# A change to a kernel

A Trainium2 kernel in raw Bass. Each change is traced through the code before it is run; then its result is given, and at the end why.

## The inputs

From the reference program:

~~~python
D_MODEL = 2048
BATCH = 1
SEQ = 256
DEPTH = 2
CHUNK = 64
N_MIXERS = 4
HEAD_DIM = 128
MIX_HEADS = D_MODEL // HEAD_DIM
DIFF_QK_DIM = HEAD_DIM // 2
Q_BLOCK = 128
N_BUCKETS = 32
BUCKET_MAX_DIST = 128
GMLP_WIDTH = D_MODEL
GMLP_BLOCK = 128
GMLP_GROUPS = MIX_HEADS
SWA_WINDOW = 128
SWA_WINDOW_CHUNKS = SWA_WINDOW // CHUNK
SWA_KV_HEADS = MIX_HEADS // 4
SSM_WIDTH = D_MODEL // 2
SSM_GROUP = 16
SSM_GROUPS = SSM_WIDTH // SSM_GROUP
SSM_STATE = 64
MEM_LEN = 256
MEM_HEADS = 4
MEM_WIDTH = MEM_HEADS * HEAD_DIM
FFN_HIDDEN = ((8 * D_MODEL // 3 + 255) // 256) * 256
A_PROJ = 2 * MIX_HEADS * 2 * DIFF_QK_DIM + MIX_HEADS * HEAD_DIM
A_OUT = MIX_HEADS * HEAD_DIM
B_PROJ = 2 * GMLP_WIDTH
B_OUT = GMLP_WIDTH
C_PROJ = (MIX_HEADS + 2 * SWA_KV_HEADS) * HEAD_DIM
C_OUT = MIX_HEADS * HEAD_DIM
D_PROJ = SSM_WIDTH
D_OUT = SSM_WIDTH
EPS = 1e-6
kernel_name = 'hybrid_chunk_causal_trunk'
~~~

The reference program's inputs, by name, type and shape:

~~~text
x: float32 [1, 256, 2048]
mem: float32 [1, 256, 2048]
rel_bias: float32 [32, 16]
norm_mix_g: float32 [2, 2048]
norm_mem_g: float32 [2, 2048]
norm_ffn_g: float32 [2, 2048]
mem_w_kv: float32 [2, 2048, 1024]
mem_q_norm_g: float32 [2, 128]
mem_k_norm_g: float32 [2, 128]
ffn_w_gate: float32 [2, 2048, 5632]
ffn_w_up: float32 [2, 2048, 5632]
ffn_w_down: float32 [2, 5632, 2048]
a_w_in: float32 [1, 2048, 6656]
a_w_out: float32 [1, 2560, 2048]
a_q_norm_g: float32 [1, 64]
a_k_norm_g: float32 [1, 64]
a_lambda_q1: float32 [1, 64]
a_lambda_k1: float32 [1, 64]
a_lambda_q2: float32 [1, 64]
a_lambda_k2: float32 [1, 64]
a_subln_g: float32 [1, 128]
b_w_in: float32 [1, 2048, 4608]
b_w_out: float32 [1, 2560, 2048]
b_ln_g: float32 [1, 2048]
b_ln_b: float32 [1, 2048]
b_w_s: float32 [1, 16, 128, 128]
b_b_s: float32 [1, 16, 128]
c_w_in: float32 [0, 2048, 3584]
c_w_out: float32 [0, 2560, 2048]
c_q_norm_g: float32 [0, 128]
c_k_norm_g: float32 [0, 128]
c_sinks: float32 [0, 16]
d_w_in: float32 [0, 2048, 1536]
d_w_out: float32 [0, 1536, 2048]
d_lambda_re: float32 [0, 64, 64]
d_lambda_im: float32 [0, 64, 64]
d_log_dt: float32 [0, 64]
d_B_re: float32 [0, 64, 64, 16]
d_B_im: float32 [0, 64, 64, 16]
d_C_re: float32 [0, 64, 16, 64]
d_C_im: float32 [0, 64, 16, 64]
d_D: float32 [0, 64, 16]
d_glu_w: float32 [0, 1024, 2048]
d_glu_b: float32 [0, 2048]
~~~

## The kernel

This version passes the check below. Parts that the changes do not touch are left out, as marked.

~~~python
import collections
import math
from contextlib import ExitStack
import numpy as np
import concourse.bass as bass
from concourse import mybir
F32 = mybir.dt.float32
F32R = mybir.dt.float32r
ALU = mybir.AluOpType
ACT = mybir.ActivationFunctionType
AX = mybir.AxisListType
P = 128
D = 2048
SEQ = 256
TOK = SEQ // P
MEM = 256
BLOCK = 512
KT = D // P
HEADS = 16
HD = 128
QK = 64
MEM_HEADS = 4
FFN = 5632
FT = FFN // P
OT = (D + MEM_HEADS * HD) // P
CHUNK_KT = 2
RING = 4
QT = D // BLOCK
HPB = BLOCK // HD
# ... lines 30 to 36 left out
IN_CHUNKS = KT // CHUNK_KT
OUT_CHUNKS = OT // CHUNK_KT
DOWN_CHUNKS = FT // CHUNK_KT
PAIRS = FFN // BLOCK
# ... lines 41 to 62 left out
END_SUM_T = (END_SUM[1] + 1, END_SUM[1] + 3)
AHEAD = 3
HOOK = 4
# ... lines 66 to 94 stand in the diff
    return KEPT_AT[layer].index(at - after) + layer * len(KEPT_AT[0])
MIX_PLACE = {2: 2, 4: 0, 6: 1, 3: 3}
MIX_ORDER = ((2, 4, 3, 6), (2, 4, 6))
MIX_SPLIT = ((4, 3, 6, 2), (4, 6, 2))
# ... lines 99 to 101 left out
PAIR_CHUNKS = 2 * IN_CHUNKS
TAIL_UNITS = 4
DOWN = (Plan(DOWN_CHUNKS, (4, 6, 8, 11, 13, 15, 18, 20)), Plan(DOWN_CHUNKS, (5, 7, 10, 12, 15, 17), TAIL_UNITS))
OUT = (Plan(OUT_CHUNKS, (5, 8)), Plan(OUT_CHUNKS, (5, 8)))
# ... lines 106 to 108 left out
MIX_MAKE, MIX_HIGH, MIX_LOW = 6, 5, 4
GATE_UP_HIGH, GATE_UP_LOW = ((1, 3, 6, 8), (4, 7, 9)), ((2, 4, 7, 9), (5, 8, 10))
# ... lines 111 to 124 left out
def unit_steps(at, count, every, transpose_at, output_at):
    def unit(offset):
# ... lines 127 to 151 left out
class Tally:
    def __init__(self):
        self.n = collections.Counter()
    def add(self, name, by=1):
        self.n[name] += by
    def at(self, name, more=0):
        return self.n[name] + more
def trunk(nc, x, mem, rel_bias, norm_mix_g, norm_mem_g, norm_ffn_g, mem_w_kv, mem_q_norm_g,
# ... lines 160 to 163 left out
    with ctx:
        sem = lambda name: ctx.enter_context(nc.semaphore(name))
        sb = lambda name, shape, dt=F32: ctx.enter_context(nc.sbuf_tensor(name, shape, dt))
# ... lines 167 to 266 left out
        aT_lo = sb("aT_lo", [P, FT, SEQ], F32R)
        aT_hi = sb("aT_hi", [P, FT, SEQ], F32R)
        def four_tiles(tensor, k):
            return tensor[:, k:k + 2 * HPB, :].rearrange("p (s a) q -> p s (a q)", a=2)
        gate_up_sums = [(four_tiles(aT_hi, k), four_tiles(aT_lo, k), sum_raw[i])
                        for i, k in enumerate((FT - 2 * HPB, FT - 4 * HPB))]
        gate_up_sums.append((x_hi[:, :, :], x_lo[:, :, :], x_raw))
# ... lines 274 to 294 stand in the diff
                     for plan, other in zip(DOWN, (in_stream[0], in_hidden))]
        out_sums = [(out_hi[i][:, :, :], out_lo[i][:, :, :], out_raw[i]) for i in range(2)]
        out_sets = [[out_sums[i % 2] for i in range(len(plan.sevens))] for plan in OUT]
        raw_tiles = raw[:, :, :, :].rearrange("p r a n -> p (r a) n")
        oT_lo = aT_lo[:, 0:OT, :]
        oT_hi = aT_hi[:, FT - OT:FT, :]
        xqT = (xq_a, xq_b)
        e_diff = e_buf[:, :, :, :].rearrange("p u c k -> p (u c k)")[:, 0:2 * DIFF_WIDTH].rearrange("p (i k) -> p i k", i=2)
        mem_T = ((aT_hi[:, 0:KT, :], aT_lo[:, OT:OT + KT, :]),
                 (aT_hi[:, FT - OT:FT - OT + KT, :], aT_lo[:, 0:KT, :]))
# ... lines 305 to 340 left out
        step = sem("step")
# ... lines 342 to 359 left out
        sums_used = sem("sums_used")
# ... lines 361 to 368 left out
        x_spilled = sem("x_spilled")
# ... lines 370 to 380 left out
        def wait(engine, sem, value):
            if value > 0:
                engine.wait_ge(sem, value)
# ... lines 384 to 408 left out
        def layer_steps(layer, b, cross_step, diff_step):
            if b in ((2, 3), (3, 4))[layer]:
                return (lambda c: cross_step(IN_CHUNKS * (b - 2 - layer) + c)) if cross_step else None, CROSS_HOOK
            if layer == 0 and b >= 4:
                group, third = divmod(b - 4, 3)
                return (lambda c: diff_step(group, IN_CHUNKS * third + c)), DIFF_HOOKS[third]
# ... lines 415 to 422 left out
        DOWN_LAST = ("stream", 2 * QT - 1)
        kept_uses, uses = [], 0
# ... lines 425 to 433 stand in the diff
        @block.sync
        def _(sp):
            tally = Tally()
            def load(w, k0, first_col):
                ring_turn, slot = ring_place(tally)
                if ring_turn > 0:
                    sp.wait_ge(chunk_split, tally.at("chunk", 1 - RING))
                sp.dma_start(raw[:, slot], w[:, k0:k0 + CHUNK_KT, first_col:first_col + BLOCK]
                             ).then_inc(raw_loaded[slot], 16)
                tally.add("chunk")
            def ktiles(w):
                return w.rearrange("(k p) n -> p k n", p=P)
            def load_block(w, b, chunks, steps=None):
                for c in chunks:
                    load(ktiles(w), c * CHUNK_KT, b * BLOCK)
                    if steps is not None:
                        steps(c)
            x_t = x[0].rearrange("(t p) n -> p t n", p=P)
            def kept_transfers(layer, at):
                for i, (after, w) in enumerate(zip(KEPT_LOADS, (ffn_w_gate, ffn_w_up))):
                    n = kept_step(layer, at, after)
                    if n is not None:
                        if i == 0 and n == 0:
                            sp.wait_ge(pow_asked, GIVEN[N_MIX0])
                        elif i == 0 and n == len(KEPT_AT[0]):
                            sp.wait_ge(x_spilled, 16 * 2 * QT)
# ... lines 460 to 466 stand in the diff
                    stored = (high_stored, low_stored)[half]
                    for i, after in enumerate(places):
                        n = kept_step(layer, at, after)
                        if n is not None:
                            sp.wait_ge(ready, n + 1)
                            part = slice(2 * i, 2 * i + 2)
                            sp.dma_start(kept_dram[n, half, :, part, :], tile[:, part, :].bitcast(F32)).then_inc(stored, 16)
                if 0 <= at - X_AGAIN[layer] < QT:
                    j = at - X_AGAIN[layer]
                    for stored in (high_stored, low_stored):
                        sp.wait_ge(stored, 32 * sum(len(steps) for steps in KEPT_AT[:layer + 1]))
                    if layer == 0:
                        sp.dma_start(x_res[:, :, columns(j)], x_t[:, :, columns(j)]).then_inc(x_loaded[j], 16)
# ... lines 480 to 489 stand in the diff
                    half, tile = divmod(i, 4)
                    sp.dma_start((x_hi, x_lo)[half][:, tile, :].bitcast(F32), kept_dram[n, half, :, tile, :]).then_inc(kept_fetched, 16)
            mem_t = mem[0].rearrange("(t p) n -> p t n", p=P)
            def load_memory(i):
                part = slice(i * CHUNK_KT * P, (i + 1) * CHUNK_KT * P)
                sp.dma_start(side[:, :, part], mem_t[:, :, part]).then_inc(mem_loaded[i], 16)
# ... lines 496 to 505 left out
            for i in range(2):
                part = slice(i * QK, (i + 1) * QK)
                sp.dma_start(table[ROW_AQ:ROW_AQ + 1, part], a_q_norm_g).then_inc(table_loaded, 16)
                sp.dma_start(table[ROW_AK:ROW_AK + 1, part], a_k_norm_g).then_inc(table_loaded, 16)
# ... lines 510 to 538 left out
        def _(pe):
# ... lines 540 to 543 left out
            def product(side_T, outs, c, order, first, last_one, ready=(), token_first=False):
                hi, lo = side_T
                _, slot = ring_place(tally)
                pe.wait_ge(chunk_split, tally.at("chunk", 1))
                if c in ready:
                    pe.wait_ge(T_free, tally.at("t"))
                steps = [(a, t) for a in range(CHUNK_KT) for t in range(TOK)]
# ... lines 551 to 564 left out
            def memory_product(c):
# ... lines 566 to 569 left out
                def high_low(side, weights, i):
                    part = slice(i * width, (i + 1) * width)
# ... lines 572 to 580 left out
                for i in range(parts):
                    if i < parts - 1:
                        pe.wait_ge(first_hi, 1)
                    else:
                        pe.wait_ge(hi_ready, tally.at("chunk", 1))
# ... lines 586 to 589 left out
                pe.wait_ge(chunk_split, tally.at("chunk", 1))
# ... lines 591 to 594 left out
            def transpose4(tile, loaded=None):
# ... lines 596 to 600 left out
                wait(pe, T_free, tally.at("t"))
                wait(pe, s_free, asked["diff_scores"])
                wait(pe, exp_done, asked["cross_scores"])
                wait(pe, at_copied, asked["transposed"])
# ... lines 605 to 613 left out
            def spatial_weights(j):
                pe.wait_ge(ws_loaded, 16)
                wait(pe, T_free, tally.at("t"))
                wait(pe, exp_done, asked["cross_scores"])
                wait(pe, at_copied, asked["transposed"])
# ... lines 619 to 640 left out
            def mix(j):
# ... lines 642 to 645 left out
                wait(pe, T_free, tally.at("t"))
# ... lines 647 to 672 left out
            def seven_first(side_T, unit, adds, sums, first, last_one):
                hi, lo = side_T
                _, slot = ring_place(tally)
                pe.wait_ge(chunk_split, tally.at("chunk", 1))
# ... lines 677 to 681 left out
            def seven_second(side_T, unit, place, weights, adds, sums, first, last_one, kept=False):
                hi, lo = side_T
                _, slot = ring_place(tally)
                pe.wait_ge(chunk_split, tally.at("chunk", 1))
# ... lines 686 to 690 left out
                if kept:
                    tally.add("kept")
                    pe.wait_ge(kept_fetched, 16 * len(KEPT_FETCHES) * tally.at("kept"))
                else:
                    tally.add("made")
                    pe.wait_ge(sums_split, tally.at("made"))
# ... lines 697 to 702 left out
                last.then_inc(sums_used, 1)
            def run_pair(pair, plan, side_T, weights, banks, events, fresh=False, end=False, order=None, split=None, extra_mix=False):
                order = order or range(plan.units)
                adds, sums = pair_banks(pair, *banks)
                wait(pe, y0_copied, tally.at("partial"))
                wait(pe, partial_made, tally.at("partial"))
                t_banks[0] = sums[2]
                for c, (u, g) in enumerate(plan.seq):
                    for event in events.get(c, ()):
                        after(*event)
                    if c in plan.first:
                        i = plan.first.index(c)
                        if split is not None:
                            pe.wait_ge(mixes_split, tally.at("mix", split.index(u) + 1))
                        elif fresh:
                            tally.add("mix", 2 if i == 1 and extra_mix else 1)
                            pe.wait_ge(mixes_split, tally.at("mix"))
                        seven_first(side_T, order[u], adds, sums, i == 0, i == len(plan.sevens) - 1)
# ... lines 721 to 727 stand in the diff
                        if plan is GATE_UP_FIRST and c == len(plan.seq) - 1:
                            tally.add("mix", len(split))
                            pe.wait_ge(mixes_split, tally.at("mix"))
                        product(side_T, (adds[g], adds[2 + g]), u, order, u == 0, u == plan.units - 1,
                                token_first=(end and c == len(plan.seq) - 1))
                t_banks[0] = T_BANKS
            def cross_scores(layer, n):
                h0, t = CROSS_UNITS[n]
                u = FIRST_UNIT[f"cross {layer}"] + n
                wait(pe, T_free, tally.at("t"))
                wait(pe, exp_done, u)
# ... lines 739 to 744 left out
            def cross_transpose(layer, n):
                u = FIRST_UNIT[f"cross {layer}"] + n
                pe.wait_ge(exp_done, u + 1)
                wait(pe, T_free, tally.at("t"))
                wait(pe, at_copied, u)
# ... lines 750 to 775 left out
            def diff_scores(n):
                wait(pe, T_free, tally.at("t"))
                wait(pe, s_free, n)
                pe.wait_ge(at_copied, FIRST_UNIT["diff"] + n)
                group = n // HPB
                for t, first, keys in DIFF_PARTS:
                    for i in range(2):
                        part = slice(i * QK, (i + 1) * QK)
# ... lines 784 to 788 left out
            def diff_transpose(n):
                u = FIRST_UNIT["diff"] + n
                pe.wait_ge(probs, n + 1)
                wait(pe, T_free, tally.at("t"))
                wait(pe, at_copied, u)
# ... lines 794 to 824 left out
            stream_T = (hT_hi, hT_lo)
# ... lines 826 to 830 left out
            def memory_piece(i):
                pe.wait_ge(mem_loaded[i], 16)
                wait(pe, T_free, i - 1)
                wait(pe, memory_kept, i - 1)
# ... lines 835 to 871 left out
            for layer, blocks in enumerate((A_BLOCKS, B_BLOCKS)):
                for b, (kind, j, _) in enumerate(blocks):
                    steps, hook = layer_steps(layer, b, lambda at: cross_step(layer, at), diff_step)
# ... lines 875 to 877 left out
                if layer == 0:
# ... lines 879 to 887 left out
                    wait(pe, s_free, HEADS)
# ... lines 889 to 899 left out
                    banks = (2 * parity[0], 2 * (parity[0] ^ 1))
                    events = {HOOK: [("stream", 3)]}
                else:
                    banks = (2 * parity[0], 2 * (parity[0] ^ 1))
                    run_pair(PAIRS + 1, OUT[0], mixer_T, out_sets[0], banks, {HOOK: [("mix", QT - 1)], HOOK + 2: [("gated", QT - 1)]},
                             fresh=True, order=OUT_ORDER)
# ... lines 906 to 915 stand in the diff
                              DOWN_DONE_T: [("collected", 0), ("stream", 2)]}
                else:
                    events = {DOWN_NEXT: [("final", 1)]}
                run_pair(PAIRS + 1, DOWN[1], hidden_T, down_sums[1], banks, events, fresh=True, end=(layer == 1))
# ... lines 920 to 922 left out
        def _(act):
            tally = Tally()
            def splits(count, tiles=CHUNK_KT):
                for _ in range(count):
                    ring_turn, slot = ring_place(tally)
                    act.wait_ge(raw_loaded[slot], ring_turn * 16 + 16)
                    if ring_turn > 0:
                        act.wait_ge(chunk_used, tally.at("chunk", 1 - RING))
                    nc.scalar.activation(w_hi[:, slot, 0:tiles], raw[:, slot, 0:tiles], ACT.Copy).then_inc(hi_ready, 1)
                    tally.add("chunk")
            def high_sums(weights):
                act.wait_ge(weights_summed, tally.at("made", 1))
                nc.scalar.activation(weights[0], weights[2][:, :, :], ACT.Copy).then_inc(sums_hi, 1)
                tally.add("made")
            def high_mix(place, made=1):
                act.wait_ge(mixes_made, tally.at("mix", made))
# ... lines 939 to 943 left out
            def block_banks():
                base = 2 * parity[0]
                parity[0] ^= 1
                act.wait_ge(chunk_used, tally.at("chunk", -AHEAD - 1))
                return base
            def scrap_free():
                wait(act, transposed, tally.at("t"))
                wait(act, sums, tally.at("sums"))
# ... lines 952 to 986 left out
            def stage1(kind, j, untransposed=0):
# ... lines 988 to 999 left out
                elif kind in ("spatial", "gated"):
                    base = block_banks()
                    if kind == "gated":
                        wait(act, y_ready, tally.at("y"))
# ... lines 1004 to 1075 left out
            def run_pair(pair, plan, weights, banks, events, mixes=None, end=False, early=(), made=None, layer=None):
                split = MIX_SPLIT[layer] if layer is not None else None
                _, sums = pair_banks(pair, *banks)
                t_banks[0] = sums[2]
                for c in range(len(plan.seq)):
                    ahead = c + AHEAD
                    if c in early:
                        for event in events.get(c, ()):
                            event()
                    if ahead in plan.second:
# ... lines 1086 to 1092 stand in the diff
                    if c not in early:
                        for event in events.get(c, ()):
                            event()
                    if mixes is not None and c in mixes:
                        i = mixes.index(c)
                        if pair < PAIRS:
                            high_mix(MIX_PLACE[split[i]], MIX_ORDER[layer].index(split[i]) + 1 - i)
                        else:
                            high_mix(i % 2, made[i] if made else 1)
                    if plan.sevens and c == plan.second[-1]:
                        act.wait_ge(chunk_used, tally.at("chunk", -RING))
                        nc.scalar.activation(partial[:, 0, :], bank[sums[0]][:, :], ACT.Copy).then_inc(y0_copied, 1)
                        tally.add("partial")
                t_banks[0] = T_BANKS
            def copy_T(u, width):
                act.wait_ge(at_done, u + 1)
                wait(act, o_done, u - 1)
                nc.scalar.activation(at_T[:, u % 2, 0:width], bank[AT_BANK][:, 0:width], ACT.Copy).then_inc(at_copied, 1)
            def cross_step(layer, at):
                s, tr, _ = cross_steps(at)
                if s is not None:
# ... lines 1114 to 1116 left out
                    wait(act, at_done, u - 1 if layer == 0 else max(u - 1, FIRST_UNIT["cross 1"]))
# ... lines 1118 to 1218 left out
            def spill(j):
                act.dma_start(x_dram[:, :, columns(j)], x_res[:, :, columns(j)]).then_inc(x_spilled, 16)
# ... lines 1221 to 1234 left out
            for layer, blocks in enumerate((A_BLOCKS, B_BLOCKS)):
                for b, (kind, j, _) in enumerate(blocks):
                    steps, hook = layer_steps(layer, b, lambda at: cross_step(layer, at), diff_step)
                    previous += outputs_due(layer, b)
                    if layer == 0 and b == 0:
                        steps = bias_in_cross
                    run_block(previous, IN_CHUNKS, steps=steps, hook=hook, kept=(layer, b * IN_CHUNKS))
                    previous = [(kind, j)]
                if layer == 0:
                    previous += [("outputs", QT - 2)]
                    run_block(previous, 2 * OUT_EARLY, hook=HOOK + 1,
                              steps=lambda at: diff_step(QT - 1, at, tail_steps), kept=(0, len(blocks) * IN_CHUNKS))
# ... lines 1247 to 1250 left out
                    banks = (2 * (parity[0] ^ 1), 2 * parity[0])
                    events = {0: [lambda: stage1("stream", 3)], HOOK: [lambda: stage2("stream", 3)]}
                else:
                    banks = (2 * (parity[0] ^ 1), 2 * parity[0])
                    mixes = [tuple(c - OUT_HIGH for c in plan.first) for plan in OUT]
                    events = {0: [lambda: stage1("gated", QT - 1)], HOOK + 2: [lambda: stage2("gated", QT - 1)]}
                    run_pair(PAIRS + 1, OUT[0], out_sets[0], banks, events, mixes[0], made=OUT_MADE[0])
# ... lines 1258 to 1261 left out
                    run_pair(PAIRS, OUT[1], out_sets[1], banks, events, mixes[1], made=OUT_MADE[1])
                    events = {1: [lambda: stage1("stream", first + 2)], 2: [lambda: stage1("stream", first + 3, untransposed=1)],
                              OUT_HOOKS[0]: [lambda: stage2("stream", first + 2)], OUT_HOOKS[1]: [lambda: stage2("stream", first + 3)]}
                def fetch(j):
                    if j == 0:
                        act.wait_ge(x_spilled, 16 * QT * (1, 3)[layer])
                        act.wait_ge(sums_used, tally.at("seven"))
# ... lines 1269 to 1280 stand in the diff
                for j, c in enumerate(FETCH):
                    events.setdefault(c, []).append(lambda j=j: fetch(j))
                run_pair(PAIRS, DOWN[0], down_sums[0], banks, events, mixes[0])
# ... lines 1284 to 1289 left out
                run_pair(PAIRS + 1, DOWN[1], down_sums[1], banks, events, mixes[1], end=(layer == 1))
# ... lines 1291 to 1297 left out
        def _(dve):
# ... lines 1299 to 1303 left out
            def splits(count, tiles=CHUNK_KT):
                for _ in range(count):
                    _, slot = ring_place(tally)
                    dve.wait_ge(hi_ready, tally.at("chunk", 1))
                    nc.vector.tensor_tensor(w_lo[:, slot, 0:tiles], raw[:, slot, 0:tiles], w_hi[:, slot, 0:tiles].bitcast(F32),
                                            ALU.subtract).then_inc(chunk_split, 1)
                    tally.add("chunk")
            sets_used = []
# ... lines 1312 to 1316 left out
                return nc.vector.tensor_tensor(total[:, 3, :], tiles[:, b11, :], total[:, 2, :], ALU.subtract)
            def sum_weights(weights):
# ... lines 1319 to 1325 stand in the diff
                n = kept_step(layer, at, KEPT_SUM)
                if n is not None:
                    dve.wait_ge(kept_loaded, 32 * (n + 1))
                    wait(dve, low_stored, 32 * n)
                    sums_of(x_raw, kept_raw, 0).then_inc(kept_summed, 1)
                n = kept_step(layer, at, KEPT_LOW)
# ... lines 1332 to 1335 left out
            def low_sums(weights):
                hi, lo, total = weights
                tally.add("made")
                dve.wait_ge(sums_hi, tally.at("made"))
                nc.vector.tensor_tensor(lo, total[:, :, :], hi.bitcast(F32), ALU.subtract).then_inc(sums_split, 1)
            def mix_hidden(i, unit, before, source):
                wait(dve, sums_used, before + max(i - 1, 0))
                mix_unit(mix_raw[:, i % 2, :, :], unit, source)
            def mix_unit(mixes, unit, source):
                part = slice(unit * CHUNK_KT, (unit + 1) * CHUNK_KT)
# ... lines 1346 to 1360 left out
            def block_banks(ahead=AHEAD + 1, spare=False):
                dve.wait_ge(chunk_used, tally.at("chunk", -ahead))
# ... lines 1363 to 1367 left out
            def ask_pow(source, count, width):
                q = tally.n["pow"]
                assert ROOTS[q][0] == count
                wait(dve, pow_given, q)
# ... lines 1372 to 1374 left out
            def norm_sums(groups):
                tally.add("sq")
                dve.wait_ge(squares, tally.at("sq"))
                wait(dve, pow_given, tally.n["pow"])
# ... lines 1379 to 1389 left out
            def norm_apply(base, groups, norm):
# ... lines 1391 to 1393 left out
                if norm is not None:
                    wait(dve, transposed, tally.at("t"))
                    for t in range(TOK):
                        part = slice(t * groups, (t + 1) * groups)
# ... lines 1398 to 1430 left out
            def norm_of_stream():
                tally.add("sums", QT)
                dve.wait_ge(sums, tally.at("sums"))
                wait(dve, pow_given, tally.n["pow"])
# ... lines 1435 to 1447 left out
            def stage1a(kind, j, ahead=AHEAD + 1):
# ... lines 1449 to 1454 left out
                elif kind == "cross_out":
                    layer = j
                    dve.wait_ge(o_done, FIRST_UNIT[f"cross {layer}"] + len(CROSS_UNITS))
                    wait(dve, transposed, tally.at("t"))
                    link(nc.vector.reciprocal(r2[:, 0:TOK * MEM_HEADS], cross_sum[:, :, :].rearrange("p t h -> p (t h)")))
                    times_heads(O_BANKS, r2, MEM_HEADS)
                elif kind == "stream":
                    if (kind, j) == DOWN_LAST:
                        dve.wait_ge(chunk_used, tally.at("chunk", -AHEAD - 1))
# ... lines 1464 to 1488 left out
            def gated(j):
# ... lines 1490 to 1492 left out
                wait(dve, transposed, tally.at("t"))
                for t in range(TOK):
                    for i in range(HPB):
                        part = slice(i * P, (i + 1) * P)
# ... lines 1497 to 1500 left out
            def stage2(kind, j, hidden=None):
                part = slice((j % QT) * HPB, (j % QT + 1) * HPB)
# ... lines 1503 to 1506 left out
                elif kind == "cross_out":
                    part = slice(HEADS, HEADS + MEM_HEADS)
# ... lines 1509 to 1524 left out
            def normalise_v(j):
                if j == 0:
                    dve.wait_ge(ln_loaded, 32)
                part = columns(j)
# ... lines 1529 to 1543 left out
            def take_pair(adds, layer, reused=False):
                dve.wait_ge(chunk_used, tally.at("chunk", -AHEAD - 1))
# ... lines 1546 to 1553 left out
            def collect(sums, half=None):
                tally.add("partial")
                dve.wait_ge(y0_copied, tally.at("partial"))
                dve.wait_ge(sums_used, tally.at("seven"))
# ... lines 1558 to 1570 left out
            def run_pair(pair, plan, weights, banks, events, mixes=None, half=None, end=False, early=(), make=MIX_MAKE,
                         source=(aT_hi, aT_lo), order=None, layer=None):
                split = MIX_SPLIT[layer] if layer is not None else None
                order = order or range(plan.units)
                sums = pair_banks(pair, *banks)[1]
                t_banks[0] = sums[2]
                before = tally.n["seven"]
                for c in range(len(plan.seq)):
                    ahead = c + AHEAD
# ... lines 1580 to 1600 stand in the diff
                            event()
                    if not end or ahead < len(plan.seq):
                        splits(1, 1 if ahead in plan.second else CHUNK_KT)
# ... lines 1604 to 1606 left out
                    if half is not None and c + make in plan.first:
                        i = plan.first.index(c + make)
                        mix_hidden(i, order[plan.sevens[i]], before, source)
# ... lines 1610 to 1639 left out
            def cross_step(layer, at):
                s, _, _ = cross_steps(at)
                if s is not None:
# ... lines 1643 to 1645 left out
                    wait(dve, exp_done, u - 1)
# ... lines 1647 to 1649 left out
            def diff_step(group, at, steps_of=diff_steps):
                s, _, _ = steps_of(at)
                if s is not None:
# ... lines 1653 to 1656 left out
                    wait(dve, at_done, u)
# ... lines 1658 to 1720 left out
            def first_stream(c):
                if c % 2 == 1:
                    j = c // 2
                    part = slice(j * HPB, (j + 1) * HPB)
# ... lines 1725 to 1752 left out
            for layer, blocks in enumerate((A_BLOCKS, B_BLOCKS)):
                for b, (kind, j, _) in enumerate(blocks):
                    steps, hook = layer_steps(layer, b, lambda at: cross_step(layer, at), diff_step)
# ... lines 1756 to 1765 left out
                if layer == 0:
                    previous += [("outputs", QT - 2)]
                    run_block(previous, 2 * OUT_EARLY, hook=HOOK + 1,
                              steps=lambda at: diff_step(QT - 1, at, tail_steps),
# ... lines 1770 to 1774 left out
                    banks = (2 * (parity[0] ^ 1), 2 * parity[0])
                    events = {0: [lambda: stage1a("stream", 3)], HOOK: [lambda: stage2("stream", 3)]}
                else:
                    banks = (2 * (parity[0] ^ 1), 2 * parity[0])
# ... lines 1779 to 1783 left out
                    run_pair(PAIRS + 1, OUT[0], out_sets[0], banks, events, mixes[0], half=0, **mixer)
                    def take_out(half):
                        dve.wait_ge(chunk_used, tally.at("chunk", -AHEAD - 1))
                        adds = pair_banks(PAIRS + 1 - half, *banks)[0]
# ... lines 1788 to 1793 left out
                    events[OUT_EXTRA[0]] = [lambda: mix_unit(mixes_at[MIX_PLACE[MIX_EXTRA]][2], MIX_EXTRA, (hT_hi, hT_lo))]
                    events[OUT_EXTRA[2]] = [lambda: low_mix(MIX_PLACE[MIX_EXTRA])]
# ... lines 1796 to 1808 stand in the diff
                fetches[0] += 1
                run_pair(PAIRS, DOWN[0], down_sums[0], banks, events, mixes[0], half=0)
                first_adds = pair_banks(PAIRS, *banks)[0]
                down_adds[0] = pair_banks(PAIRS + 1, *banks)[0]
                ready = y_ready if layer == 0 else x_final
                def take_first():
                    dve.wait_ge(chunk_used, tally.at("chunk", -AHEAD - 1))
# ... lines 1816 to 1818 left out
                def take_third():
                    dve.wait_ge(chunk_used, tally.at("chunk", -AHEAD - 1))
# ... lines 1821 to 1828 left out
            for t in range(TOK):
                if t == 0:
                    dve.wait_ge(first_token_done, 1)
                else:
                    dve.wait_ge(chunk_used, tally.at("chunk"))
# ... lines 1834 to 1836 left out
        def _(pool):
# ... lines 1838 to 1842 left out
            def sum_weights(weights, used):
                ring_turn, slot = ring_place(tally)
                b11, b21, b12, b22 = range(CHUNK_KT * slot, CHUNK_KT * slot + 4)
                total = weights[2]
                for s in (slot, slot + 1):
                    pool.wait_ge(raw_loaded[s], ring_turn * 16 + 16)
                wait(pool, sums_used, used)
                link(nc.gpsimd.tensor_tensor(total[:, 0:2, :], raw_tiles[:, b22:b21:-1, :], raw_tiles[:, b21:b22 + 1:2, :],
                                             ALU.subtract))
# ... lines 1852 to 1864 stand in the diff
                                    pattern=[[-1, P]], channel_multiplier=1).then_inc(consts, 1)
            pool.wait_ge(biasT_loaded, 16)
# ... lines 1867 to 1869 left out
            for q, (count, norm) in enumerate(ROOTS):
# ... lines 1871 to 1874 left out
                if norm in (N_FFN0, N_FFN1):
                    layer = (N_FFN0, N_FFN1).index(norm)
# ... lines 1877 to 1892 stand in the diff
        "b_w_in", "b_w_out", "b_ln_g", "b_ln_b", "b_w_s", "b_b_s"]
def kernel(**inputs):
# ... lines 1895 to 1908 left out
~~~

## The check

Each version is built for the chip and then run in the instruction-level simulator with its race detector on. The run must end, and the outputs must be finite and agree with the reference within bounds. A version can fail by a data race, a semaphore race, a deadlock, NaN or inf, wrong values, a read of memory that it has not written, or a refusal by the build. The simulator fills memory that was never written with NaN and refuses most reads of bytes that still belong to an earlier tile. The race detector takes semaphore waits and drains, with what follows from them, as order. Queue order serves between TensorE's matmuls and transposes, except in the row-tile case below; on another engine it does not order a compute instruction's write after an earlier compute instruction's read, whatever the distance. It also counts as data races, when nothing orders them, two engines on one PSUM bank and 32-partition quadrant, reads included; two matmuls from different row tiles of one tiling mode into one bank and quadrant; and two Pool instructions in which different Q7 cores both read or both write the same 16 partitions, the cores being counted from each operand's start partition. A wait on an engine's compute instruction covers its earlier compute instructions. Most reads of SBUF or PSUM bytes last written under another tensor's name are refused, padding included.

## Change 1, to the kernel above

~~~diff
--- before.py
+++ after.py
@@ -66,29 +66,35 @@
 KEYS_HOOK = 5
 CROSS_HOOK = 7
 class Plan:
-    def __init__(self, units, sevens=(), tail=0):
-        self.units, self.sevens = units, sevens
+    def __init__(self, units, sevens=(), tail=0, kept=None):
+        self.units, self.sevens, self.kept = units, sevens, kept
         self.seq = [(u, g) for u in range(units - tail) for g in range(2)]
         self.seq += [(u, g) for g in range(2) for u in range(units - tail, units)]
         self.first = tuple(2 * u for u in sevens)
         self.second = tuple(2 * u + 1 for u in sevens)
         self.after = tuple(2 * u + 2 for u in sevens)
-GATE_UP, GATE_UP_FIRST = Plan(IN_CHUNKS, (2, 3, 4, 6)), Plan(IN_CHUNKS, (4, 6))
-GATE_UP_LAST = Plan(IN_CHUNKS, (2, 4, 6))
+GATE_UP_FIRST, GATE_UP_LAST = Plan(IN_CHUNKS, (4, 6)), Plan(IN_CHUNKS, (2, 4, 6))
+GATE_UP_EARLY, GATE_UP_LATE = Plan(IN_CHUNKS, (2, 3, 4, 6), kept=2), Plan(IN_CHUNKS, (2, 3, 4, 6), kept=3)
 LATE = (FT - 4 * HPB) // HPB + 1
-LATE_SETS = ((2, 0, 2), (0, 2, 0), (2, 2, 2))
+LATE_SETS = {PAIRS - 2: (0, 2, 0), PAIRS - 1: (2, 2, 2)}
 SPILL, FETCH = (1, 3, 5, 7), (1, 3, 5, 7)
 GATE_UP_PARTS = tuple(u // 2 for u in GATE_UP_LAST.sevens)
-KEPT_UNIT = 2
-KEPT_PAIRS = range(1, LATE)
-KEPT = [(layer, pair) for layer in range(2) for pair in KEPT_PAIRS]
-KEPT_AT = ((-1, 12, 23, 35, 47, 59, 71, 83, 95), (21, 33, 45, 57, 68))
-KEPT_SUM, KEPT_HIGH, KEPT_LOW = 0, 2, 3
-KEPT_LOADS, KEPT_STORES_HIGH, KEPT_STORES_LOW = (1, 2), (10, 11), (12, 13)
+KEPT_PAIRS = [range(1, last + 1) for last in (9, 8)]
+KEPT = [(layer, pair) for layer in range(2) for pair in KEPT_PAIRS[layer]]
+KEPT_AT = ((-1, 12, 21, 30, 39, 49, 58, 67, 76, 85, 97), (18, 27, 37, 47, 57, 66))
+assert len(KEPT) == sum(len(steps) for steps in KEPT_AT)
+KEPT_SUM, KEPT_HIGH, KEPT_LOW = 0, 1, 2
+KEPT_LOADS, KEPT_STORES_HIGH, KEPT_STORES_LOW = (2, 3), (8, 9), (10, 11)
 KEPT_FETCHES = (-2, -1, 1, 2, 4, 5, 7, 8)
 MIXER_LOADS = (12, 25, 33)
 SPILL_AGAIN = (5, 6, 7, 8)
 X_AGAIN = (KEPT_AT[0][-1] + 12 + 3, KEPT_AT[1][-1] + 12 + 3)
+def plan_of(layer, pair):
+    if pair == 0:
+        return GATE_UP_FIRST
+    if pair in KEPT_PAIRS[layer]:
+        return GATE_UP_EARLY if pair < LATE else GATE_UP_LATE
+    return GATE_UP_LAST
 def kept_step(layer, at, after):
     if at - after not in KEPT_AT[layer]:
         return None
@@ -274,21 +280,18 @@
         mixes_at = [(mix_hi[:, i], mix_lo[:, i], mix_raw[:, i]) for i in range(2)]
         mixes_at.append((mix_hi2[:, :, :], mix_lo2[:, :, :], mix_raw2[:, :, :]))
         mixes_at.append((mix_hi3[:, :, :], mix_lo3[:, :, :], mix_raw3[:, :, :]))
-        def buffers(pair):
-            if pair >= LATE:
-                return [gate_up_sums[i] for i in LATE_SETS[pair - LATE]]
+        def buffers(layer, pair):
             if pair == 0:
                 return [gate_up_sums[1], gate_up_sums[0]]
-            made = iter([gate_up_sums[(pair + i) % 2] for i in range(len(GATE_UP.sevens) - 1)])
-            return [gate_up_sums[2] if u == KEPT_UNIT else next(made) for u in GATE_UP.sevens]
-        def is_kept(pair, u):
-            return pair in KEPT_PAIRS and u == KEPT_UNIT
+            plan = plan_of(layer, pair)
+            if plan.kept is None:
+                return [gate_up_sums[i] for i in LATE_SETS[pair]]
+            made = iter([gate_up_sums[(pair + i) % 2 if pair < LATE else 0] for i in range(len(plan.sevens) - 1)])
+            return [gate_up_sums[2] if u == plan.kept else next(made) for u in plan.sevens]
         def uses_since(weights, history):
             if weights[2] in history:
                 return history[::-1].index(weights[2])
             return len(history)
-        def plan_of(pair):
-            return GATE_UP_FIRST if pair == 0 else GATE_UP if pair < LATE else GATE_UP_LAST
         in_stream = [(four_tiles(hT_hi, k), four_tiles(hT_lo, k), down_raw[i]) for i, k in enumerate((0, KT // 2))]
         in_hidden = (four_tiles(aT_hi, 0), four_tiles(aT_lo, 0), used_raw)
         down_sums = [[(in_stream[1], other)[i % 2] for i in range(len(plan.sevens))]
@@ -425,9 +428,9 @@
         for layer in range(2):
             uses += sum(len(plan.sevens) for plan in OUT) * layer
             for pair in range(PAIRS):
-                for u in plan_of(pair).sevens:
+                for u in plan_of(layer, pair).sevens:
                     uses += 1
-                    if is_kept(pair, u):
+                    if u == plan_of(layer, pair).kept:
                         kept_uses.append(uses)
             uses += sum(len(plan.sevens) for plan in DOWN)
         block = ctx.enter_context(nc.Block())
@@ -460,7 +463,8 @@
                         if n > 0:
                             sp.wait_ge(high_stored, 32 * n)
                         at_layer, pair = KEPT[n]
-                        part = slice(KEPT_UNIT * CHUNK_KT, (KEPT_UNIT + 1) * CHUNK_KT)
+                        unit = plan_of(at_layer, pair).kept
+                        part = slice(unit * CHUNK_KT, (unit + 1) * CHUNK_KT)
                         sp.dma_start(kept_raw[:, CHUNK_KT * i:CHUNK_KT * (i + 1), :], ktiles(w[at_layer])[:, part, columns(pair)]
                                      ).then_inc(kept_loaded, 16)
                 for half, (places, ready, tile) in enumerate(((KEPT_STORES_HIGH, kept_high, x_hi), (KEPT_STORES_LOW, kept_low, x_lo))):
@@ -480,10 +484,10 @@
                     else:
                         sp.dma_start(x_res[:, :, columns(j)], x_dram[:, :, columns(j)]).then_inc(x_fetched, 16)
             def kept_fetch(layer, pair, at):
-                if pair in KEPT_PAIRS and at in KEPT_FETCHES:
+                if pair in KEPT_PAIRS[layer] and at in KEPT_FETCHES:
                     i = KEPT_FETCHES.index(at)
                     n = KEPT.index((layer, pair))
-                    if i == 0 and pair == KEPT_PAIRS[0]:
+                    if i == 0 and pair == 1:
                         sp.wait_ge(x_spilled, 16 * QT * (1, 3)[layer])
                     elif i == 0:
                         sp.wait_ge(sums_used, kept_uses[n - 1])
@@ -721,7 +725,7 @@
                     elif c in plan.second:
                         i = plan.second.index(c)
                         seven_second(side_T, order[u], i % 2 if pair >= PAIRS else MIX_PLACE[u], weights[i], adds, sums, i == 0, i == len(plan.sevens) - 1,
-                                     is_kept(pair, u))
+                                     u == plan.kept)
                         if i == len(plan.sevens) - 1:
                             tally.add("partial")
                     else:
@@ -906,10 +910,10 @@
                     run_pair(PAIRS, OUT[1], mixer_T, out_sets[1], banks, {OUT_HOOKS[0]: [("stream", 0)], OUT_HOOKS[1]: [("stream", 1)]},
                              fresh=True, order=OUT_ORDER, extra_mix=True)
                     events = {OUT_HOOKS[0]: [("stream", 2)], OUT_HOOKS[1]: [("stream", 3)]}
-                run_pair(0, plan_of(0), stream_T, buffers(0), banks, events, split=MIX_SPLIT[layer])
+                run_pair(0, plan_of(layer, 0), stream_T, buffers(layer, 0), banks, events, split=MIX_SPLIT[layer])
                 hidden = {GATE_HOOK: [("hidden", 0)]}
                 for pair in range(1, PAIRS):
-                    run_pair(pair, plan_of(pair), stream_T, buffers(pair), banks, hidden)
+                    run_pair(pair, plan_of(layer, pair), stream_T, buffers(layer, pair), banks, hidden)
                 run_pair(PAIRS, DOWN[0], hidden_T, down_sums[0], banks, hidden, fresh=True)
                 if layer == 0:
                     events = {HOOK: [("stream", 0)], DOWN_NEXT: [("stream", 1)],
@@ -1086,7 +1090,7 @@
                         splits(1, 1)
                         i = plan.second.index(ahead)
                         tally.add("seven")
-                        if not is_kept(pair, plan.sevens[i]):
+                        if plan.sevens[i] != plan.kept:
                             high_sums(weights[i])
                     elif not end or ahead < len(plan.seq):
                         splits(1)
@@ -1269,12 +1273,12 @@
                     act.dma_start(x_res[:, :, columns(j)], x_dram[:, :, columns(j)]).then_inc(x_fetched, 16)
                 for j, c in enumerate(SPILL):
                     events.setdefault(c, []).append(lambda j=j: spill(j))
-                run_pair(0, plan_of(0), buffers(0), banks, events, GATE_UP_HIGH[layer], layer=layer)
+                run_pair(0, plan_of(layer, 0), buffers(layer, 0), banks, events, GATE_UP_HIGH[layer], layer=layer)
                 def hidden_events(hidden):
                     return {0: [lambda: take_pair(layer)],
                             GATE_HOOK: [lambda: stage2("hidden", layer, hidden)]}
                 for pair in range(1, PAIRS):
-                    run_pair(pair, plan_of(pair), buffers(pair), banks, hidden_events(aT_hi[:, (pair - 1) * HPB:pair * HPB, :]),
+                    run_pair(pair, plan_of(layer, pair), buffers(layer, pair), banks, hidden_events(aT_hi[:, (pair - 1) * HPB:pair * HPB, :]),
                              early=(GATE_HOOK,))
                 mixes = [tuple(c - MIX_HIGH for c in plan.first) for plan in DOWN]
                 events = hidden_events(aT_hi[:, FT - HPB:FT, :])
@@ -1319,7 +1323,7 @@
                 ring_turn, slot = ring_place(tally)
                 for s in (slot, slot + 1):
                     dve.wait_ge(raw_loaded[s], ring_turn * 16 + 16)
-                wait(dve, sums_used, tally.at("seven", -uses_since(weights, sets_used)))
+                wait(dve, sums_used, len(sets_used) - uses_since(weights, sets_used))
                 sets_used.append(weights[2])
                 sums_of(weights[2], raw_tiles, CHUNK_KT * slot).then_inc(weights_summed, 1)
             def sum_kept(layer, at):
@@ -1580,21 +1584,21 @@
                     def next_sums():
                         if ahead in plan.first:
                             i = plan.first.index(ahead)
-                            if is_kept(pair, plan.sevens[i]):
+                            if plan.sevens[i] == plan.kept:
                                 sets_used.append(weights[i][2])
-                            elif i == 0 and LATE <= pair < PAIRS:
+                            elif i == 0 and LATE <= pair < PAIRS and plan.kept is None:
                                 dve.wait_ge(weights_summed, tally.at("made", 1))
                                 sets_used.append(weights[i][2])
                             else:
                                 sum_weights(weights[i])
-                    if pair != KEPT_PAIRS[0]:
+                    if pair != 1:
                         next_sums()
                     if ahead in plan.after:
                         i = plan.after.index(ahead)
-                        if not is_kept(pair, plan.sevens[i]):
+                        if plan.sevens[i] != plan.kept:
                             low_sums(weights[i])
                         tally.add("seven")
-                    if pair == KEPT_PAIRS[0]:
+                    if pair == 1:
                         next_sums()
                     if c in early:
                         for event in events.get(c, ()):
@@ -1796,13 +1800,13 @@
                     run_pair(PAIRS, OUT[1], out_sets[1], banks, events, mixes[1], half=1, **mixer)
                     events = {0: [lambda: take_out(1)], OUT_HOOKS[0]: [lambda: stage2("stream", first + 2)],
                               OUT_HOOKS[1]: [lambda: stage2("stream", first + 3)]}
-                run_pair(0, plan_of(0), buffers(0), banks, events, GATE_UP_LOW[layer], layer=layer)
+                run_pair(0, plan_of(layer, 0), buffers(layer, 0), banks, events, GATE_UP_LOW[layer], layer=layer)
                 def hidden_events(pair, part):
                     hidden = (aT_lo[:, part, :], aT_hi[:, part, :])
                     return {0: [lambda: take_pair(pair_banks(pair - 1, *banks)[0], layer, pair == PAIRS)],
                             GATE_HOOK: [lambda: stage2("hidden", layer, hidden)]}
                 for pair in range(1, PAIRS):
-                    run_pair(pair, plan_of(pair), buffers(pair), banks, hidden_events(pair, slice((pair - 1) * HPB, pair * HPB)),
+                    run_pair(pair, plan_of(layer, pair), buffers(layer, pair), banks, hidden_events(pair, slice((pair - 1) * HPB, pair * HPB)),
                              early=(GATE_HOOK,))
                 mixes = [tuple(c - MIX_LOW for c in plan.first) for plan in DOWN]
                 events = hidden_events(PAIRS, slice(FT - HPB, FT))
@@ -1852,13 +1856,13 @@
                 link(nc.gpsimd.tensor_tensor(total[:, 2, :], raw_tiles[:, b12, :], total[:, 0, :], ALU.subtract))
                 nc.gpsimd.tensor_tensor(total[:, 3, :], raw_tiles[:, b11, :], total[:, 2, :], ALU.subtract
                                         ).then_inc(weights_summed, 1)
-            def sum_pair(pair):
+            def sum_pair(layer, pair):
                 start = tally.n["chunk"]
-                tally.n["chunk"] = start + plan_of(pair).first[0]
-                before = [weights[2] for weights in buffers(pair - 1)]
-                sum_weights(buffers(pair)[0], tally.at("seven", -uses_since(buffers(pair)[0], before)))
+                tally.n["chunk"] = start + plan_of(layer, pair).first[0]
+                before = [weights[2] for weights in buffers(layer, pair - 1)]
+                sum_weights(buffers(layer, pair)[0], tally.at("seven", -uses_since(buffers(layer, pair)[0], before)))
                 tally.n["chunk"] = start + PAIR_CHUNKS
-                tally.add("seven", len(plan_of(pair).sevens))
+                tally.add("seven", len(plan_of(layer, pair).sevens))
             nc.gpsimd.memset(halves[:, :], -0.5)
             link(nc.gpsimd.memset(ident[:, :], 0.0))
             nc.gpsimd.affine_select(out=ident[:, :], in_=ident[:, :], compare_op=ALU.not_equal, fill=1.0, base=0,
@@ -1877,16 +1881,14 @@
                     blocks = 4 + sum(len(b) for b in (A_BLOCKS, B_BLOCKS)[:layer + 1])
                     tally.n["chunk"] = (IN_CHUNKS * blocks + QT * OUT_CHUNKS * (layer + 1) + PAIR_CHUNKS
                                         + layer * (PAIRS * PAIR_CHUNKS + QT * DOWN_CHUNKS))
-                    per_layer = sum(len(plan_of(p).sevens) for p in range(PAIRS)) + sum(len(p.sevens) for p in DOWN)
-                    tally.n["seven"] = (layer * (per_layer + sum(len(p.sevens) for p in OUT)) + len(GATE_UP_FIRST.sevens))
+                    layer_0 = sum(len(plan_of(0, p).sevens) for p in range(PAIRS)) + sum(len(p.sevens) for p in DOWN)
+                    tally.n["seven"] = (layer * (layer_0 + sum(len(p.sevens) for p in OUT)) + len(GATE_UP_FIRST.sevens))
                     for pair in range(1, PAIRS):
-                        if is_kept(pair, plan_of(pair).sevens[0]):
+                        if pair in KEPT_PAIRS[layer]:
                             tally.add("chunk", PAIR_CHUNKS)
-                            tally.add("seven", len(plan_of(pair).sevens))
+                            tally.add("seven", len(plan_of(layer, pair).sevens))
                             continue
-                        if pair == LATE:
-                            pool.wait_ge(x_spilled, 16 * QT * (1, 3)[layer])
-                        sum_pair(pair)
+                        sum_pair(layer, pair)
 _INS = ["x", "mem", "rel_bias", "norm_mix_g", "norm_mem_g", "norm_ffn_g", "mem_w_kv", "mem_q_norm_g",
         "mem_k_norm_g", "ffn_w_gate", "ffn_w_up", "ffn_w_down", "a_w_in", "a_w_out", "a_q_norm_g",
         "a_k_norm_g", "a_lambda_q1", "a_lambda_k1", "a_lambda_q2", "a_lambda_k2", "a_subln_g",
~~~

### Trace

1. Hunks in order.
 - `Plan` gains `kept`. `GATE_UP` splits into EARLY (kept 2) and LATE (kept 3), both with sevens (2, 3, 4, 6).
 - `LATE_SETS` is keyed by pairs 9 and 10.
 - `KEPT_PAIRS` becomes 1..9 and 1..8. `KEPT_AT`, the offsets and `plan_of(layer, pair)` are new.
 - `buffers(layer, pair)` gives pairs 8 and up set 0 for made units.
 - `kept_uses`, the SP kept loads and `kept_fetch` follow the plan.
 - PE, ACT and DVE replace `is_kept` by `plan.kept`.
 - The DVE wait on `sums_used` gets a new value.
 - Pool's `sum_pair` takes the layer, its counts change, and its `x_spilled` wait goes.

2. Constants. FT=44, HPB=4 and PAIRS=11, so LATE=(44-16)/4+1=8. KEPT holds 9+8=17 entries and KEPT_AT holds 11+6=17, so the assert holds. The order of KEPT is layer 0 first, but entries 9 and 10 (layer 1, pairs 1 and 2) are prepared in layer 0's steps. `unit = plan_of(at_layer, pair).kept` and `w[at_layer]` take the entry's own layer, so this is consistent. The declaration of `kept_dram` is left out; n now reaches 16.

3. Which tiles do the sets occupy? Set 0 is aT tiles 36..43, set 1 is 28..35, set 2 is x_hi/x_lo/x_raw. Hidden (pair-1) is written during the next pair: pair 8 writes tiles 28..31, pair 9 writes 32..35, pair 10 writes 36..39. Pairs 8 and 9 now use only set 0 and set 2, and pair 10 only set 2. Thus no live set is overwritten. Set 1 last serves pair 7 unit 6, and set 0 pair 9 unit 6, the same unit as before.

4. Does reusing set 0 for units 2, 4 and 6 of pair 8 race? At DVE c=5 (ahead=8) unit 4 is summed. History ends [set0 for unit 2, set2 for kept unit 3], so `uses_since`=1. The wait is `len(sets_used) - 1`, the count through unit 2. The old expression would have used "seven", which at that point has not counted unit 3 (its `after` is 8, handled after `next_sums`), so it would be one too small. The new value is exact. ACT's `high_sums` follows `weights_summed` and `low_sums` follows `sums_hi`, so hi, lo and raw are all behind that wait.

5. Can that wait deadlock? Unit 2's second half is at PE c=5, needing chunk 5 and unit 2's `sums_split`. DVE finished low sums for unit 2 at c=3 (ahead=6) and split through chunk 7. SP's chunk 9, wanted by the sum, needs chunk 5 split. All precede, so it moves. For unit 6 (ahead=12, c=9) the wait is on unit 4 at PE c=9, whose low sums came at DVE c=7; chunks through 11 are split. Pair 9 unit 2 in layer 0 (c=1) waits on pair 8's PE c=13, already supplied.

6. Is the new value equal elsewhere? Pair 0 (4, 6), OUT (5, 8) and DOWN are spaced by two units or more, so seven equals `len(sets_used)` there. Every branch of `next_sums` appends once per seven, Pool's and kept ones included. In EARLY pair 2, unit 4 uses set 1, last used by pair 1 unit 6; history has two later entries, so it waits through that use. Exact.

7. Pool counts. Layer 0 visits pair 10 only, layer 1 pairs 9 and 10; DVE's Pool branch has `plan.kept is None`, the same set. Layer 0 sevens are 2+36+3=41, plus 14 for DOWN; layer 1 adds OUT's 4, as the `uses` loop does. Layer 0 pair 10 needs set 2: buffers(0, 9) is [0, 2, 0, 0], so uses_since=2, which is through pair 9 unit 3. Layer 1 pair 9 needs set 0: buffers(1, 8) ends in set 0, so the full count. Pair 10 then looks at (0, 2, 0) and subtracts 1.

8. The removed `pool.wait_ge(x_spilled, ...)`: what else orders Pool's x_raw write after the spill? SP waits `x_spilled` before pair 1's fetch; the fetch raises `kept_fetched`; PE waits on it before the seven that raises `sums_used`; Pool waits on `sums_used` for a later seven. The full-count wait on each link carries the order. Layer 1 pair 9 unit 4 on DVE waits through pair 8's kept use, so it lies on the same chain.

9. Can Pool and DVE increments of `weights_summed` swap? Pool needs `raw_loaded` for pair 10 chunk 5, loaded after DVE split pair 10 chunk 1, and that split follows pair 9's last sum on DVE. The order is carried by `chunk_split` and `raw_loaded`. DVE waits for Pool's increment before its next sum.

10. Kept preparation at the minimum spacing, 9 (12 to 21). Entry K' stores at +8..+11, that is K-1, K, K+1 and K+2. SP loads at K+2 and K+3 after `high_stored` 32n, whose stores were issued by K. DVE's sum at K waits `kept_loaded` and `low_stored` 32n, which together need SP through K+3. Chunk K+3 needs only chunks through K-1 split, already done. kept_raw is reused only after `high_stored`, hence after `kept_summed`. x_hi and x_lo are rewritten by ACT at K+1 and DVE at K+2, behind the sum's waits. No cycle appears. Where DVE runs step -1 is left out.

11. `X_AGAIN` becomes 112..115 and 81..84. The last stores are at 108 and 77, so all stores are issued first and SP waits for their full totals. Layer 0 has diff groups 0..2 in blocks 4..12; with 13 blocks the tail begins at 104, and must reach 115. `OUT_EARLY` is left out; old code needed 113. Chunks not depending on the last head group number eight of ten, which would give 16 tail steps, an inference only. In layer 1 the range moves earlier.

12. Fetches: `kept_uses` counts unit 3 as the second seven in LATE pairs, matching PE. Pair 9's fetch at -2 waits on pair 8's unit 3 at PE c=7, reachable from SP step 14. PE's `kept_fetched` total of 128 per entry covers all eight DMAs. The last fetch, at step 8, needs only chunks 0..4 split, before PE reaches unit 3 at c=7.

13. Unit 3's mix (place 3) is now read through pair 9. Who might overwrite it is in left-out lines; printed writers in pairs 8 and 9 touch only aT and set 2.

14. No fault follows from printed lines. The riskiest new access is the triple use of set 0 in pair 8, closed by `len(sets_used) - uses_since(weights, sets_used)`. Residual risk is the tail length, the allocation of `kept_dram` and the storage of unit 3's mix. The expected result is a pass.

Verdict before the run: it passes the check (chance of passing: 82 in 100).

### Result

The version passed the check.

## Why change 1 passed

A near version failed with a data race:

~~~text
RaceCondition: Single-core race (core 0)
WRITE(sum_raw0) without proper synchronization with prior op READ(aT_lo) which is PE instruction #4129, but this WRITE is only synchronized with PE instructions through #4118.
Prior Instruction I-6913 :  PE Matmult out=[dt.float32@bank3_set:[[512, 128], [1, 512]]] in=[dt.float32r@aT_lo_set+9216:[[11264, 128], [1, 512]], dt.float32r@mix_hi2_set:[[512, 128], [1, 128]]] start_tensor_calc=False stop_tensor_calc=False tile_size=(128, 128) tile_position=(0, 0) 
[cut]
~~~

From that version to this one:

~~~diff
--- before.py
+++ after.py
@@ -1324,5 +1324,5 @@
                 for s in (slot, slot + 1):
                     dve.wait_ge(raw_loaded[s], ring_turn * 16 + 16)
-                wait(dve, sums_used, tally.at("seven", -uses_since(weights, sets_used)))
+                wait(dve, sums_used, len(sets_used) - uses_since(weights, sets_used))
                 sets_used.append(weights[2])
                 sums_of(weights[2], raw_tiles, CHUNK_KT * slot).then_inc(weights_summed, 1)
~~~

The place that could most easily break is pair 8, where units 2, 4 and 6 all take `gate_up_sums[0]`, with kept unit 3 between the first two. DVE prepares unit 4 at c=5 (ahead=8). `next_sums()` runs before the `ahead in plan.after` branch, so `tally.add("seven")` has not yet counted unit 3, whose `after` is 8. `sets_used` already holds it.

With S sevens before the pair, `len(sets_used)` is S+2 and `uses_since` is 1. The new line waits for S+1, through unit 2. The old one gave S+1-1 = S, which misses unit 2.

The near version's message fits. `aT_lo_set+9216` is tile 36 (36 × 256), set 0's low half. `mix_hi2` is place 2, which `MIX_PLACE` gives to unit 2. The write to `sum_raw0` was ordered only through PE #4118, not the reader #4129. The pair is likely layer 0, pair 8. That `sum_raw0` shares bytes with `aT_lo` comes from the message; the declaration is left out.

In the passing kernel the old count was also one short beside kept unit 2. There the set's earlier use lay in the previous pair, and the `chunk_used` wait in `take_pair` at c=0 had covered that pair.

The deciding rule, from the check: a write needs a wait that covers the earlier read on the other engine.

The trace in hindsight. Step 4 decided it: it found the old expression "one too small" because unit 3 was not yet counted, which is the near version's fault. Its hi, lo and raw ordering agrees with the message. Two sentences were too broad, and the verdict does not rest on either. Step 1 gives "pairs 8 and up set 0 for made units", but that holds only for kept pairs: `LATE_SETS` gives pair 10 only set 2, and layer 1's pair 9 sets 0, 2, 0. Step 13 says that the printed writers "touch only aT and set 2", but they also write `raw`, `w_hi`, `w_lo`, `partial` and set 0's raw sums. No other false step was found.

Steps 10, 11 and 13 rested partly on left-out lines: where step -1 runs, the tail length behind "an inference only", and who may overwrite unit 3's mix. Step 2 left the declaration of `kept_dram` open. The pass settles these for the simulator: the 17 kept entries fit, the tail reaches its x reloads, and no race on unit 3's mix was reported. A run on a chip is not run.

To carry over. When a buffer is reused within one pass across an interleaved use that is logged early but tallied late, check that the wait's total and its "uses since" offset come from the same history at that point in the loop.
